# A change to a kernel

A Trainium2 kernel in raw Bass. Each change is traced through the code before it is run; then its result is given, and at the end why.

## The inputs

From the reference program:

~~~python
D_MODEL = 1024
BATCH = 1
SEQ = 256
DEPTH = 2
HEAD_DIM = 64
HEADS_PER_GROUP = 8
DILATION_GROUPS = ((128, 1), (512, 4), (2048, 16))
N_GROUPS = len(DILATION_GROUPS)
ATTN_WIDTH = N_GROUPS * HEADS_PER_GROUP * HEAD_DIM
ATTN_OUT_WIDTH = HEADS_PER_GROUP * HEAD_DIM
CONV_CH = D_MODEL
CONV_WIDTH = 31
D_FF = ((8 * D_MODEL // 3 + 255) // 256) * 256
IN_WIDTH = 3 * ATTN_WIDTH + 2 * CONV_CH + 2 * D_MODEL
ROPE_THETA = 10000.0
Q_BLOCK = 128
EPS = 1e-6
NEG = -1e30
RNN_WIDTH = 1024
RNN_BLOCKS = 16
RNN_CONV = 4
LRU_C = 8.0
NSA_HEADS = 16
NSA_KV_HEADS = 4
GQA_REP = NSA_HEADS // NSA_KV_HEADS
CMP_BLOCK = 32
CMP_STRIDE = 16
CMP_HIDDEN = 128
SLC_BLOCK = 64
SLC_TOPK = 4
WINDOW = 256
Q_CHUNK = 64
FORCE_BONUS = 1.0e4
ROPE_THETA_2 = 500000.0
ROPE_DIM = HEAD_DIM // 4
SC_WIDTH = D_MODEL
SC_CONV = 3
D_FF_2 = 2816
FFN_CONV = 3
NEG_2 = -1e30
AB_SPLITS = (RNN_WIDTH, RNN_WIDTH, NSA_HEADS * HEAD_DIM) + (NSA_KV_HEADS * HEAD_DIM,) * 6 + (3 * NSA_HEADS,)
def setup_inputs(seed=0):
    out = dict(first_inputs(seed))
    for name, value in second_inputs(seed + 1).items():
        if name != "x":
            out[name + "_2"] = value
    return out
def setup_inputs(seed=0):
    import zlib
    import numpy as np
    out = dict(_drawn_inputs(seed))
    spreads = {}
    factors = {'ffn1_norm': 2.679,
     'mix_norm': 3.199,
     'q_norm': 8.0,
     'k_norm': 8.0,
     'conv_ln_g': 2.694,
     'ffn2_norm': 3.201,
     'norm_ffn_post_2': 3.105,
     'lru_b_r_2': 8.0,
     'lru_b_i_2': 8.0,
     'cmp_pe_k_2': 45.493,
     'cmp_pe_v_2': 8.0,
     'sc_conv_b_2': 6.031,
     'ffn_conv_b_2': 3.492}
    for name, (base, spread) in spreads.items():
        noise = np.random.default_rng([zlib.crc32(name.encode()), seed]).standard_normal(out[name].shape)
        drawn = base * np.exp(spread * noise) if base else spread * noise
        out[name] = __import__('jax').numpy.asarray(drawn.astype(out[name].dtype))
    for name, factor in factors.items():
        out[name] = (out[name] * factor).astype(out[name].dtype)
    return out
~~~

## The kernel

This version passes the check below. Parts that the changes do not touch are left out, as marked.

~~~python
import math
from contextlib import ExitStack
import numpy as np
import concourse.bass as bass
from concourse import mybir
ALU = mybir.AluOpType
ACT = mybir.ActivationFunctionType
F32 = mybir.dt.float32
F32R = mybir.dt.float32r
X_AXIS = mybir.AxisListType.X
P = 128
D_MODEL = 1024
SEQ = 256
DEPTH = 2
KT = D_MODEL // P
TT = SEQ // P
D_FF = 2816
FT = D_FF // P
HD = 64
GROUPS = 3
GH = 8
GT = GH * HD // P
QT = GROUPS * GT
# ... lines 24 to 27 left out
NSA_HEADS = 16
NSA_KV = 4
# ... lines 30 to 39 left out
MOD_PARTS = 6
RAW = 6
MOD_BUF = 2
# ... lines 43 to 48 left out
class Count:
    def __init__(self):
        self.count, self.now, self.per, self.before = {}, None, {}, {}
    def next(self, sem, k=1):
        self.count[sem.name] = n = self.count.get(sem.name, 0) + k
        return n if self.now is None else self.now * self.per[sem.name] + n
    def last(self, sem):
        return self.count[sem.name]
    def skip(self, sem, k):
        self.count[sem.name] = self.count.get(sem.name, 0) + k
    def turn(self, i, per):
        self.now, self.per = i, {sem.name: k for sem, k in per}
        self.before = {name: self.count.get(name, 0) for name in self.per}
# ... lines 62 to 67 left out
def vector_columns():
    at, n = {}, 0
    for l in range(DEPTH):
        for name, width in (("ffn1_norm", KT), ("mix_norm", KT), ("ffn2_norm", KT), ("final_norm", KT),
                            ("b_in", 2 * QT + 4 * KT), ("q_gain", GROUPS), ("q_gain_swapped", GROUPS),
                            ("k_gain", GROUPS), ("k_gain_swapped", GROUPS), ("conv_w", KT * CONV_TAPS),
                            ("conv_b", KT), ("conv_ln_g", KT), ("conv_ln_b", KT), ("b_conv_proj", KT),
                            ("mod_b", MOD_PARTS * KT), ("mix_pre", KT), ("mix_post", KT), ("ffn_pre", KT),
# ... lines 76 to 79 left out
                        ("lam", KT), ("sc_conv_w", KT * SHORT_TAPS), ("sc_conv_b", KT), ("pe_k", CMP_BLOCK // 2),
                        ("pe_v", CMP_BLOCK // 2), ("wk2", P), ("wv2", HD)):
        at[name, 0] = n
        n += width
    return at, n
# ... lines 85 to 91 stand in the diff
                      ("cmp0", N_CMP), ("cmp1", N_CMP), ("seen0", 1), ("seen1", 1),
                      ("own_rep", NSA_REP)):
    TABLES[_name] = (N_TAB, _width)
    N_TAB += _width
NORM_TAB = P + 2
def residue_order():
    return np.arange(SEQ).reshape(SEQ // 4, 2, 2).transpose(1, 0, 2).reshape(-1)
def shape_tables():
    t = {}
    eye = np.eye(P, dtype=np.float64)
    t["identity"] = eye
    t["mean_all"] = np.full((P, P), 1.0 / D_MODEL)
    head = np.kron(np.eye(P // HD), np.ones((HD, HD)))
    t["mean_head"] = head / HD
    def rotation(half):
        r = np.zeros((HD, HD))
        for d in range(half):
            r[d + half, d] = -1.0
# ... lines 110 to 116 stand in the diff
        pick[par] = 1.0
        t[f"dup{par}"] = np.kron(pick, np.concatenate([np.eye(HD)] * 2, 1))
        t[f"rotdup{par}"] = np.kron(pick, np.concatenate([rot16] * 2, 1))
    pos = np.arange(SEQ, dtype=np.float32)
    inv = np.float32(10000.0) ** (-np.arange(0, HD, 2, dtype=np.float32) / np.float32(HD))
# ... lines 122 to 128 stand in the diff
    c, s = np.ones((HD, SEQ)), np.zeros((HD, SEQ))
    c[:2 * half] = np.tile(np.cos(ang).T, (2, 1))
    s[:2 * half] = np.tile(np.sin(ang).T, (2, 1))
    t["cos16"], t["sin16"] = np.tile(c, (2, 1)), np.tile(s, (2, 1))
    for q in range(TT):
        i = order[q * P:(q + 1) * P][:, None]
        own = order[q * P:(q + 1) * P][None, :]
        blocks = []
        for (window, dil), keys in zip(((128, 1), (512, 4), (2048, 16)), (order[None, :], own, own)):
            ok = ((i - keys) % dil == 0) & (np.abs(i - keys) // dil <= window // (2 * dil))
            blocks.append(np.where(ok, 0.0, NEG))
        t[f"mask{q}"] = np.concatenate(blocks, 1)
# ... lines 141 to 145 left out
    t["own_rep"] = np.kron(np.eye(NSA_REP), np.ones((CMP_ROOM, 1)))
    t["one"] = np.ones((P, 1))
    t["eps"] = np.full((P, 1), EPS)
    return np.concatenate([t[n] for n in TABLES], 1).astype(np.float32)
def build(nc, x_in, weights, vecs_in, tables_in, bv_in, mod_in, out):
    with ExitStack() as ctx:
        def sb(name, *shape, dt=F32):
            return ctx.enter_context(nc.sbuf_tensor(name, [P, *shape], dt))
        def sem(name):
            return ctx.enter_context(nc.semaphore(name))
# ... lines 156 to 174 left out
        mod_room = sb("mod_w_buf", MOD_BUF + 2, TILE)
        mod_w, mod_sum = mod_room[:, 0:MOD_BUF], mod_room[:, MOD_BUF:]
        modv = sb("modv", DEPTH, MOD_PARTS, KT)
# ... lines 178 to 198 left out
        qf = take(QT, SEQ)
        kf = take(QT, SEQ)
        vt = take(TT, QT * P)
        gates = take(2 * KT, SEQ)
        z_buf = take(2, 2 * SEQ)
# ... lines 204 to 209 stand in the diff
        head_roots = nmax[:, TT * GH:TT * GH + 8 * TT].rearrange("p (b k) -> p b k", b=2)
        used[0] = 0
        zk = take(2, 2 * SEQ)
        kcs = take(2, NSA_KV, SEQ)
        xpad = take(KT, RNN_TAPS - 1 + SEQ)
# ... lines 215 to 221 left out
        it = take(KT, SEQ)
# ... lines 223 to 246 left out
        bank = [ctx.enter_context(nc.psum_tensor(f"bank{i}", [P, 512], F32)) for i in range(8)]
        UP = 4
        def half(b, k):
            return bank[b][:, k * SEQ:(k + 1) * SEQ]
        def two(ap):
            return ap.rearrange("p (a b) -> p a b", a=2)
        def tab(name):
            at, width = TABLES[name]
            return tabs[:, at:at + width]
        def vec(name, l, k=0, width=1):
            at = VEC[name, l] + k
            return vecs[:, at:at + width]
# ... lines 259 to 262 left out
        def compression_operand(kind):
            name = ("pe_k", "pe_v")[kind]
            for t in range(2):
                at = t * (HALF_BLOCK + P)
                pe = vec(name, 0, t * HALF_BLOCK, HALF_BLOCK)
# ... lines 268 to 292 left out
        hid_ready = sem("hidden_tile_ready")
        down_full = sem("down_bank_full")
        v_bias_full = sem("v_bias_loaded")
        high_ready = sem("high_part_ready")
        h_high = sem("normed_tile_high_part_ready")
        hm_full = sem("head_mean_in_psum")
# ... lines 299 to 306 stand in the diff
        cmean_full = sem("conv_mean_in_psum")
        centred = sem("conv_centred")
        csq_ready = sem("conv_squares_ready")
        cvar_full = sem("conv_variance_in_psum")
        croot = sem("conv_root_ready")
        cnorm = sem("conv_normed")
# ... lines 313 to 341 left out
        mod_w_full = [sem(f"mod_weight_full{i}") for i in range(MOD_BUF)]
        mod_w_used = sem("mod_weight_used")
# ... lines 344 to 378 left out
        def _(sp):
# ... lines 380 to 393 left out
            for n in range(whole * RAW, N_TILES):
                sp.wait_ge(lo_ready[n % SPLIT], (n - RAW) // SPLIT + 1)
                sp.dma_start(w_raw[:, n % RAW, :], weights[n]).then_inc(w_full[n % RAW], 16)
            sp.wait_ge(out_ready, w.next(out_ready))
            sp.dma_start(out, x[:, :, :]).then_inc(out_done, 16)
# ... lines 399 to 408 stand in the diff
            state = {"tile": 0, "pair": 0, "mod": 0, "release": False}
            owed = [None, None]
            pe.wait_ge(x_loaded, w.next(x_loaded, 32))
            def mm(o, lhs, rhs, start=True, stop=True, sig=None, share=False):
                ins = pe.matmul(o, lhs, rhs, start=start, stop=stop, skip_group_check=share)
                if sig is not None:
                    ins.then_inc(sig, 1)
                elif state["release"]:
                    ins.then_inc(w_used, 1)
                    state["release"] = False
                return ins
# ... lines 420 to 427 left out
            def product(o, n, k, hi, lo, first, last, sig=None, share=False):
                at = slice(k * P, k * P + P)
                mm(o, w_hi[:, n, at], hi, first, False, share=share)
                mm(o, w_hi[:, n, at], lo, False, False, share=share)
                mm(o, w_lo[:, n, at], hi, False, last, sig, share)
# ... lines 433 to 439 left out
            def column(o, each=None, sig=None, order=range(KT), hi=h_hi, lo=h_lo):
                n = slot()
                for k, kt in enumerate(order):
                    if each is not None:
                        pe.wait_ge(each, w.next(each))
                    product(o, n, kt, hi[:, kt, :], lo[:, kt, :], k == 0, k == KT - 1,
                            sig if k == KT - 1 else None)
                slot_done()
            def normed_pair(b):
                tiles = [slot(), slot()]
                for c, n in enumerate(tiles):
                    for kt in range(KT):
# ... lines 452 to 454 left out
                        mm(half(b, c), w_hi[:, n, at], h_hi[:, kt, :], (c, kt) == (0, 0), False, share=True)
                        mm(half(b, c), w_lo[:, n, at], h_hi[:, kt, :], False, False, share=True)
                for c, n in enumerate(tiles):
                    for kt in range(KT):
                        if c == 0:
                            pe.wait_ge(h_ready, w.next(h_ready))
                        mm(half(b, c), w_hi[:, n, kt * P:kt * P + P], h_lo[:, kt, :], False, kt == KT - 1,
                           pair_full if c and kt == KT - 1 else None, share=True)
                    slot_done()
            def column_pair(each=None, frees="pair", order=range(KT), between=None):
# ... lines 465 to 468 left out
                column(half(b, 0), each, order=order)
                if between is not None:
                    between()
                column(half(b, 1), sig=pair_full, order=order)
            def mean_squares():
                for kt in range(KT):
                    pe.wait_ge(sq_ready, w.next(sq_ready))
                    mm(half(6, 0), tab("mean_all"), work[:, kt, :], kt == 0, kt == KT - 1,
# ... lines 477 to 501 left out
            def token_product(o, tok, kt, n, at, first, last, sig=None):
                mm(o, h_hi[:, kt, tok], w_hi[:, n, at], first, False, share=True)
                mm(o, h_lo[:, kt, tok], w_hi[:, n, at], False, False, share=True)
                mm(o, h_hi[:, kt, tok], w_lo[:, n, at], False, last, sig, share=True)
# ... lines 506 to 525 left out
            def turn(o, src, sig=None):
                ins = pe.transpose(o, src, tab("identity"))
                if sig is not None:
                    ins.then_inc(sig, 1)
            def first_mixer(l):
                if l == 0:
                    pe.wait_ge(tabs_loaded, w.next(tabs_loaded, 16))
                for m in range(KT):
                    column_pair(h_ready if m == 0 else None)
                def qk_stats(i):
# ... lines 536 to 549 stand in the diff
                        pe.wait_ge(qk_ready, w.next(qk_ready))
                    for c in range(2):
                        for qt in range(TT):
                            for par in range(2):
                                at = (c * TT + qt) * 2 + par
                                mm(bank[6][par * HD:(par + 1) * HD, (c * TT + qt) * P:(c * TT + qt + 1) * P],
                                   head_roots[:, i % 2, at:at + 1].broadcast_to([P, HD]), tab("identity"),
                                   sig=spread_full if (c, qt, par) == (1, TT - 1, 1) else None)
                for i in range(QT):
# ... lines 559 to 561 left out
                for i in range(QT // 2):
                    token_pair()
                    if i == 0:
                        spread_roots(QT - 2)
                        qk_stats(QT - 1)
# ... lines 567 to 573 stand in the diff
                    if u >= 2:
                        pe.wait_ge(smax, w.next(smax))
                    for g in range(GROUPS):
                        k0, k1 = (0, SEQ) if g == 0 else (qt * P, (qt + 1) * P)
                        at = 0 if g == 0 else SEQ + (g - 1) * P
                        mm(bank[u % 2][:, at:at + k1 - k0],
                           qf[p0:p0 + HD, g * GT + hd // 2, qt * P:(qt + 1) * P],
                           kf[p0:p0 + HD, g * GT + hd // 2, k0:k1], sig=sc_full if g == GROUPS - 1 else None)
# ... lines 582 to 586 left out
                def values(u):
                    hd, qt = u // TT, u % TT
                    pe.wait_ge(pt_ready, w.next(pt_ready))
                    for b, (tt, g) in enumerate(((0, 0), (1, 0), (qt, 1), (qt, 2))):
                        mm(bank[6 + qt][:, hd * HD:(hd + 1) * HD], probs_t[:, u % 2, b * P:(b + 1) * P],
# ... lines 592 to 594 left out
                for u in range(units + 2):
                    if u < units:
                        scores(u)
                    if u < UNIT_GATES:
                        if u % 2 == 0:
                            gate_bank = pair_bank()
                        column(half(gate_bank, u % 2), sig=pair_full if u % 2 else None)
# ... lines 602 to 614 left out
                for kt in range(KT):
                    mm(half(6, 0), tab("mean_all"), conv[:, kt, :], kt == 0, kt == KT - 1,
                       cmean_full if kt == KT - 1 else None)
                pe.wait_ge(ya_ready, w.next(ya_ready))
                for i in range(KT // 2):
# ... lines 620 to 626 left out
                    if i == 1:
                        pe.wait_ge(csq_ready, w.next(csq_ready))
                        for kt in range(KT):
                            mm(half(6, 1), tab("mean_all"), work[:, kt, :], kt == 0, kt == KT - 1,
                               cvar_full if kt == KT - 1 else None)
                column_pair(csplit, order=list(range(GT, KT)) + list(range(GT)))
                for i in range(1, KT // 2):
                    column_pair(order=list(range(GT, KT)) + list(range(GT)))
                for i in range(KT // 2):
                    column_pair(gmix_ready if i == 0 else None, res_pair)
            def mod_cols():
                part = state["mod"]
                state["mod"] += 1
                pe.wait_ge(mod_w_used, KT * (part + 1))
                release, state["release"] = state["release"], False
                for m in range(KT):
                    mm(bank[7][:, m:m + 1], mod_sum[:, part % 2, m * P:(m + 1) * P], tab("one"),
                       sig=mod_col_full if m == KT - 1 else None)
                state["release"] = release
            def recurrent_nsa_mixer():
# ... lines 647 to 650 left out
                for kind in range(2):
                    for g in range(NSA_KV):
                        mm(half(2 * kind + g // 2, g % 2), tab(f"dup{g % 2}"),
                           zk[:, kind, (g // 2) * SEQ:(g // 2 + 1) * SEQ],
                           sig=kdup_full if g == NSA_KV - 1 else None)
                column_pair()
                column_pair()
                def q_rotated(i):
                    if i >= 2:
                        pe.wait_ge(qrot_free, w.next(qrot_free))
                    mm(bank[6 + i % 2][:, :], tab("rot16"), qn[:, 2 * i:2 * i + 2, :].rearrange("p a b -> p (a b)"),
                       sig=qrot_full)
                def k_rotated(kind):
                    for g in range(NSA_KV):
                        src = zk[:, kind, (g // 2) * SEQ:(g // 2 + 1) * SEQ]
                        mm(half(g // 2, g % 2), tab(f"dup{g % 2}"), src)
                        mm(half(2 + g // 2, g % 2), tab(f"rotdup{g % 2}"), src,
                           sig=kr_full if g == NSA_KV - 1 else None)
# ... lines 669 to 711 left out
                mm(bank[6][:, 0:NSA_KV * N_CMP], vec("wk2", 0, 0, P), hk)
                pe.wait_ge(hrep_ready, w.next(hrep_ready))
                for g in range(NSA_KV):
                    mm(bank[6][:, HD + g * HD:HD + (g + 1) * HD], hrep[:, g].rearrange("p a b -> p (a b)"),
                       vec("wv2", 0, 0, HD), sig=cmp_full if g == NSA_KV - 1 else None)
# ... lines 717 to 720 left out
                for qt in range(TT):
                    for par in range(2):
                        for k in range(NSA_HEADS // 2):
                            hd = 2 * k + par
                            g, p0 = hd // NSA_REP, HD * par
                            mm(bank[par][:, k * CMP_ROOM:k * CMP_ROOM + N_CMP], q_half(qn, hd, qt),
                               kcmp[p0:p0 + HD, g * N_CMP:(g + 1) * N_CMP],
                               sig=cs_full if (par, k) == (1, NSA_HEADS // 2 - 1) else None)
# ... lines 729 to 737 left out
                    for g in range(NSA_KV):
                        mm(half(6 + g // 2, g % 2), pct[:, g * P:(g + 1) * P],
                           v4[:, g].rearrange("p a b -> p (a b)"), sig=co_full if g == NSA_KV - 1 else None)
                pe.wait_ge(co_free, w.next(co_free))
                def scores(u):
# ... lines 743 to 746 left out
                    for br in range(2):
                        mm(bank[u % 2][:, br * length:(br + 1) * length], q_half(qr, hd, qt),
                           kr[p0:p0 + HD, br, hd // NSA_REP, 0:length], sig=sc_full if br else None)
# ... lines 750 to 755 left out
                def values(u):
# ... lines 757 to 762 left out
                    for br in range(2):
                        for kt in range(qt + 1):
                            at = (r * 2 + br) * HD
                            mm(bank[6 + lot % 2][:, at:at + HD],
# ... lines 767 to 800 left out
            for l in range(DEPTH):
# ... lines 802 to 810 left out
            for l in range(DEPTH):
# ... lines 812 to 817 left out
            assert state["mod"] == DEPTH * MOD_PARTS
            assert state["tile"] == N_TILES, (state["tile"], N_TILES)
        @block.scalar
        def _(act):
# ... lines 822 to 824 left out
            def first_vectors():
                act_f(c_act[:, :], vec("c", 0, 0, KT), ACT.Silu).then_inc(c_ready, 1)
# ... lines 827 to 836 left out
            def next_pair(tiles=2, wait=True):
# ... lines 838 to 841 left out
                else:
                    w.skip(pair_full, 1)
# ... lines 844 to 846 left out
            def squares(src, ready):
# ... lines 848 to 852 left out
                act_f(rinv[:, :], half(6, 0), ACT.Sqrt, bias=tab("eps")).then_inc(root_ready, 1)
            def norm(ready, shift):
                squares(x, ready)
                for kt in range(KT):
                    act.wait_ge(scaled, w.next(scaled))
                    act_f(h_hi[:, kt, :], work[:, kt, :], ACT.Identity,
                          bias=shift[:, kt:kt + 1] if shift is not None else 0.0).then_inc(h_high, 1)
                w.skip(h_ready, KT)
# ... lines 861 to 898 left out
            def first_mixer(l):
# ... lines 900 to 902 left out
                for m in range(KT):
                    b, _ = next_pair()
                    act_f(gate_a[:, m % 2, :], half(b, 1), ACT.Sigmoid,
                          bias=vec("b_in", l, KT + m)).then_inc(gate_ready, 1)
                    high_parts(state["tile"] + 2)
                def head_root(i):
                    act.wait_ge(hm_full, w.next(hm_full))
                    act_f(head_roots[:, i % 2, :], bank[2][:, 4 * TT * (i % 2):4 * TT * (i % 2 + 1)], ACT.Sqrt,
                          bias=tab("eps")).then_inc(hm_root, 1)
                for i in range(QT):
                    b, free = next_pair()
                    if i >= 1:
                        head_root(i - 1)
                    high_parts(state["tile"] + 2)
                    if i >= 2:
# ... lines 918 to 924 stand in the diff
                for i in range(QT // 2):
                    next_pair(wait=False)
                    if i == 0:
                        head_root(QT - 1)
                high_parts(state["tile"] + 2)
                def exponential(u):
                    act_f(probs[:, u % 2, :], scores_s[:, u % 2, :], ACT.Exp, bias=nmax[:, u:u + 1], scale=-1.0,
                          accum_out=rsum[:, u:u + 1]).then_inc(p_ready, 1)
                def gate_columns(u):
# ... lines 934 to 937 left out
                    if u % 2:
                        b, free = next_pair(0)
                        for c in range(2):
                            ins = act_f(gates[:, u - 1 + c, :], half(b, c), ACT.Identity,
                                        bias=vec("b_in", l, 2 * KT + 2 * QT + u - 1 + c))
                        ins.then_inc(free, 1)
                def gate_pair(i):
                    b, free = next_pair()
                    for c in range(2):
                        ins = act_f(gates[:, 2 * i + c, :], half(b, c), ACT.Sigmoid,
                                    bias=vec("b_in", l, 2 * KT + 2 * QT + 2 * i + c))
                    ins.then_inc(free, 1)
                def conv_silu(kt):
                    act.wait_ge(cnorm, w.next(cnorm))
                    act_f(work[:, kt, :].rearrange("p (h a l) -> p h a l", h=2, l=2),
                          conv[:, kt, :].rearrange("p (a h l) -> p h a l", h=2, l=2), ACT.Silu,
                          scale=vec("conv_ln_g", l, kt), bias=vec("conv_ln_b", l, kt)).then_inc(csilu, 1)
# ... lines 955 to 964 left out
                for i in range(KT // 2):
# ... lines 966 to 969 left out
                    if i == 1:
                        act.wait_ge(cvar_full, w.next(cvar_full))
                        act_f(rinv[:, :], half(6, 1), ACT.Sqrt, bias=tab("eps")).then_inc(croot, 1)
# ... lines 973 to 989 left out
            def recurrent_nsa_mixer():
# ... lines 991 to 995 left out
                for i in range(4):
                    b, free = next_pair()
                    act_f(qn[:, 2 * i:2 * i + 2, :], two(bank[b][:, :]), ACT.Copy).then_inc(free, 1)
# ... lines 999 to 1007 left out
                for m in range(KT):
# ... lines 1009 to 1011 left out
                    act_f(th[:, m, :], half(b, 0), ACT.Sigmoid, bias=vec("b_r", 0, m)).then_inc(act_link, 1)
                    act_f(it[:, m, :], half(b, 1), ACT.Sigmoid, bias=vec("b_i", 0, m)).then_inc(free, 1)
# ... lines 1014 to 1021 left out
                act_f(glog, two(bank[b][:, :])[:, :, 0:3 * NSA_HEADS], ACT.Sigmoid).then_inc(free, 1)
# ... lines 1023 to 1029 left out
                act_f(vsw[:, 0, :, :], two(bank[b][:, :]), ACT.Copy).then_inc(free, 1)
# ... lines 1031 to 1036 left out
                act_f(vsw[:, 1, :, :], two(bank[b][:, :]), ACT.Copy).then_inc(free, 1)
# ... lines 1038 to 1044 left out
                def gelu_input(i, func=ACT.Copy):
                    b, free = next_pair()
                    act_f(gg[:, 2 * i:2 * i + 2, :], two(bank[b][:, :]), func).then_inc(free, 1)
# ... lines 1048 to 1057 left out
                for kind in range(2):
                    at = kind * SEQ + (N_CMP + 1) * NSA_KV
                    ins = act_f(hb[:, kind:kind + 1], bank[3][:, at:at + 1], ACT.Identity,
                                bias=tiny[:, 6, kind:kind + 1])
                ins.then_inc(act_link, 1)
                act.wait_ge(act_link, w.next(act_link))
                for kind, o, ready in ((0, hk, hk_ready), (1, hv, hv_ready)):
                    at = kind * SEQ + NSA_KV
                    src = bank[3][:, at:at + NSA_KV * N_CMP].rearrange("p (n g) -> p g n", g=NSA_KV)
                    act_f(o.rearrange("p (g n) -> p g n", g=NSA_KV), src, ACT.Gelu_apprx_tanh,
                          bias=hb[:, kind:kind + 1]).then_inc(ready, 1)
# ... lines 1069 to 1077 left out
                def exponentials(u):
                    length = (u // NSA_HEADS + 1) * P
                    for br in range(2):
                        k = 2 * u + br
                        ins = act_f(p2[:, u % 2, br * length:(br + 1) * length],
                                    s2[:, u % 2, br * length:(br + 1) * length], ACT.Exp, bias=nmax[:, k:k + 1],
                                    scale=-1.0, accum_out=rsum[:, k:k + 1])
                    ins.then_inc(p_ready, 1)
                def rnn_columns(u):
# ... lines 1087 to 1090 left out
                    if u in RNN_UNITS:
# ... lines 1092 to 1094 left out
                        if k % 2:
                            b, free = next_pair(0)
                            act_f(yrnn_out[:, k - 1:k + 1, :], two(bank[b][:, :]), ACT.Copy).then_inc(free, 1)
# ... lines 1098 to 1115 left out
            for l in range(DEPTH):
# ... lines 1117 to 1133 left out
            for l in range(DEPTH):
                act.wait_ge(mod_ready, w.next(mod_ready, MOD_PARTS))
# ... lines 1136 to 1142 left out
        def _(dve):
# ... lines 1144 to 1146 left out
            def first_vectors():
                lam = vec("lam", 0, 0, KT)
# ... lines 1149 to 1185 left out
            def next_pair(tiles=2, wait=True):
# ... lines 1187 to 1189 left out
                else:
                    w.skip(pair_full, 1)
# ... lines 1192 to 1201 left out
            def norm(gain, shift=None):
# ... lines 1203 to 1205 left out
                for kt in range(KT):
                    v.scalar_tensor_tensor(work[:, kt, :], x[:, kt, :], gain[:, kt:kt + 1], rinv[:, :],
# ... lines 1208 to 1210 left out
            def final_norm(l):
                gain = vec("final_norm", l, 0, KT)
# ... lines 1213 to 1215 left out
                for kt in range(KT):
                    o = x if l == 0 else work
                    ins = v.scalar_tensor_tensor(o[:, kt, :], x[:, kt, :], gain[:, kt:kt + 1], rinv[:, :],
# ... lines 1219 to 1221 left out
            def split_low(raw, done):
                for kt in range(KT):
                    if kt % 2 == 0:
                        dve.wait_ge(high_ready, w.next(high_ready))
                    v.tensor_tensor(h_lo[:, kt, :], raw[:, kt, :], h_hi[:, kt, :].bitcast(F32), ALU.subtract
                                    ).then_inc(done, 1)
            def add_normed(gain, done):
# ... lines 1229 to 1231 left out
                for kt in range(KT):
                    ins = v.scalar_tensor_tensor(work[:, kt, :], y[:, kt, :], gain[:, kt:kt + 1], rinv[:, :],
# ... lines 1234 to 1236 left out
                for kt in range(0, KT, 2):
                    ins = v.tensor_tensor(x[:, kt:kt + 2, :], x[:, kt:kt + 2, :], work[:, kt:kt + 2, :], ALU.add)
                    if done is x_ready or kt == KT - 2:
                        ins.then_inc(done, 1)
# ... lines 1241 to 1262 left out
            def ffn_steps(l=None):
# ... lines 1264 to 1292 left out
                w.skip(pair_full, FT)
                state["pair"] += FT
                for b in range(4):
                    dve.wait_ge(down_full, w.next(down_full))
                    if l is None:
                        v.scalar_tensor_tensor(x[:, 2 * b:2 * b + 2, :], two(bank[b][:, :]), 0.5,
                                               x[:, 2 * b:2 * b + 2, :], ALU.mult, ALU.add).then_inc(x_ready, 1)
                    else:
                        v.tensor_copy(y[:, 2 * b:2 * b + 2, :], two(bank[b][:, :])).then_inc(y_down, 1)
            def depthwise(taps, src, dst, weight, bias):
                for m0 in range(0, KT, 2):
                    v.memset(tiny[:, 7, :], 0.0).then_inc(dve_link, 1)
                    dve.wait_ge(dve_link, w.next(dve_link))
                    for k in range(taps):
                        for m in (m0, m0 + 1):
# ... lines 1308 to 1311 left out
                            if k == 0:
                                ins = v.tensor_scalar(dst[:, m, :], src[:, m, k:k + SEQ], tap, bias(m),
# ... lines 1314 to 1320 left out
            def first_mixer(l):
                if l == 0:
                    dve.wait_ge(tabs_loaded, w.next(tabs_loaded, 16))
                norm(vec("mix_norm", l, 0, KT))
                v.memset(upad[:, :, 0:CONV_PAD], 0.0)
                v.memset(upad[:, :, CONV_PAD + SEQ:], 0.0)
                steps = depthwise(CONV_TAPS, upad, conv, lambda m, k: vec("conv_w", l, m * CONV_TAPS + k),
                                  lambda m: vec("conv_b", l, m))
# ... lines 1329 to 1331 left out
                for m in range(KT):
# ... lines 1333 to 1335 left out
                    for r in range(2):
                        at = slice(r * P, (r + 1) * P)
                        ins = v.scalar_tensor_tensor(
                            tokens[:, r], half(b, 0)[:, at].rearrange("p (a l) -> p a l", l=2), vec("b_in", l, m),
# ... lines 1340 to 1348 left out
                def q_or_k(i):
                    gain, g = "q" if i < QT // 2 else "k", (2 * i % QT) // GT
                    z, t2, root = z_buf[:, i % 2, :], sq_buf[:, i % 2, :], head_roots[:, i % 2, :]
                    dve.wait_ge(hm_root, w.next(hm_root))
                    v.reciprocal(root, root).then_inc(head_recip, 1)
# ... lines 1354 to 1361 stand in the diff
                    dve.wait_ge(dve_link, w.next(dve_link))
                    v.tensor_tensor(z, z, t2, ALU.add).then_inc(dve_link, 1)
                def scale_heads(i):
                    dst, t0 = (qf if i < QT // 2 else kf), 2 * i % QT
                    dve.wait_ge(dve_link, w.next(dve_link))
                    dve.wait_ge(spread_full, w.next(spread_full))
                    v.tensor_tensor(dst[:, t0:t0 + 2, :], two(bank[6][:, :]), two(z_buf[:, i % 2, :]), ALU.mult
                                    ).then_inc(qk_ready, 1)
                w.skip(pair_full, QT)
                state["pair"] += QT
                advance()
                for i in range(QT):
# ... lines 1374 to 1377 left out
                for i in range(QT // 2):
                    b, free = next_pair(2 if i else 0)
                    v.tensor_tensor(vt[:, :, i * SEQ:(i + 1) * SEQ], two(bank[b][:, :]),
# ... lines 1381 to 1384 left out
                    if i == 1:
                        scale_heads(QT - 1)
                for u in range(units):
                    dve.wait_ge(sc_full, w.next(sc_full))
                    qt = u % TT
                    v.tensor_tensor_reduce(scores_s[:, u % 2, :], bank[u % 2][:, :], tab(f"mask{qt}"), -SCALE, -4.0 * NEG,
# ... lines 1391 to 1394 left out
                w.skip(pair_full, UNIT_GATES // 2)
# ... lines 1396 to 1426 left out
                for i in range(KT // 2):
                    b, free = next_pair(1)
                    v.tensor_tensor(gmix[:, 2 * i:2 * i + 2, :], two(bank[b][:, :]), gates[:, 2 * i:2 * i + 2, :],
# ... lines 1430 to 1441 left out
                for i in range(KT // 2):
                    b, free = next_pair()
                    t = sq_buf[:, i % 2, :]
                    for c in range(2):
                        m = 2 * i + c
                        ins = v.scalar_tensor_tensor(t[:, c * SEQ:(c + 1) * SEQ], half(b, c), vec("b_conv_proj", l, m),
# ... lines 1448 to 1452 left out
                    v.tensor_tensor(gmix[:, 2 * i:2 * i + 2, :], gmix[:, 2 * i:2 * i + 2, :], two(t), ALU.add
                                    ).then_inc(gmix_sum, 1)
                split_low(gmix, gmix_ready)
                for i in range(KT // 2):
                    b, _ = next_pair()
                    v.tensor_tensor(x[:, 2 * i:2 * i + 2, :], two(bank[b][:, :]), x[:, 2 * i:2 * i + 2, :], ALU.add
                                    ).then_inc(res_pair, 1)
            def mod_tiles(count):
                for _ in range(count):
# ... lines 1462 to 1466 left out
                    else:
                        dve.wait_ge(mod_w_used, n)
                    dve.wait_ge(mod_w_full[n % MOD_BUF], w.next(mod_w_full[n % MOD_BUF], 16))
                    o, src, c = mod_sum[:, part % 2, :], mod_w[:, n % MOD_BUF, :], c_act[:, kt:kt + 1]
# ... lines 1471 to 1474 left out
                    ins.then_inc(mod_w_used, 1)
            def mod_vector():
                l, part = divmod(state["part"], MOD_PARTS)
# ... lines 1478 to 1481 left out
                v.tensor_tensor(o, bank[7][:, 0:KT], vec("mod_b", l, part * KT, KT), ALU.add
                                ).then_inc(dve_link if name else mod_ready, 1)
                if name:
                    dve.wait_ge(dve_link, w.next(dve_link))
                    v.scalar_tensor_tensor(o, o, 1.0, vec(name, l, 0, KT), ALU.add, ALU.mult).then_inc(mod_ready, 1)
            def recurrent_nsa_mixer():
# ... lines 1488 to 1490 left out
                def xr_pair(i):
                    b, free = next_pair()
                    v.tensor_copy(xpad[:, 2 * i:2 * i + 2, RNN_TAPS - 1:], two(bank[b][:, :])).then_inc(free, 1)
                xr_pair(0)
                xr_pair(1)
                for kind in range(2):
                    dve.wait_ge(kdup_full, w.next(kdup_full))
                    for b in range(2):
                        src = two(bank[2 * kind + b][:, :])
# ... lines 1500 to 1504 left out
                steps = depthwise(RNN_TAPS, xpad, xc, lambda m, k: vec("rnn_conv_w", 0, m * RNN_TAPS + k),
                                  lambda m: vec("rnn_conv_b", 0, m))
                def rotate_q(i):
                    dve.wait_ge(qrot_full, w.next(qrot_full))
                    t = two(rtmp[:, i % 2, :])
                    v.tensor_tensor(t, two(bank[6 + i % 2][:, :]), rows(tab("sin16"), 2), ALU.mult).then_inc(qrot_free, 1)
                    v.tensor_tensor(qr[:, 2 * i:2 * i + 2, :], qn[:, 2 * i:2 * i + 2, :], rows(tab("cos16"), 2),
# ... lines 1512 to 1530 left out
                def rotate_k(kind):
                    dve.wait_ge(kr_full, w.next(kr_full))
                    for b in range(2):
                        t = two(rtmp[:, b, :])
                        o = kr[:, kind, 2 * b:2 * b + 2, :]
                        v.tensor_tensor(t, two(bank[2 + b][:, :]), rows(tab("sin16"), 2), ALU.mult)
                        v.tensor_tensor(o, two(bank[b][:, :]), rows(tab("cos16"), 2), ALU.mult).then_inc(dve_link, 1)
# ... lines 1538 to 1596 left out
                for g in range(NSA_KV):
                    src = bank[6][:, HD + g * HD:HD + (g + 1) * HD]
                    ins = v.tensor_tensor(v4[:, g], rows(src, NSA_REP), cols(tab("own_rep"), HD), ALU.mult)
                ins.then_inc(cmp_ready, 1)
                for qt in range(TT):
                    dve.wait_ge(cs_full, w.next(cs_full))
                    by_parity = scc.rearrange("p (h par) n -> p par h n", par=2)
                    for par in range(2):
                        src = bank[par][:, 0:NSA_HEADS // 2 * CMP_ROOM].rearrange(
                            "p (h n) -> p h n", n=CMP_ROOM)[:, :, 0:N_CMP]
                        ins = v.scalar_tensor_tensor(by_parity[:, par], src, SCALE,
                                                     rows(tab(f"cmp{qt}"), NSA_HEADS // 2), ALU.mult, ALU.add)
# ... lines 1609 to 1622 left out
                    v.scalar_tensor_tensor(rc, rc, tab(f"seen{qt}"), gate, ALU.mult, ALU.mult).then_inc(dve_link, 1)
# ... lines 1624 to 1653 left out
                for u in range(nsa_units):
# ... lines 1655 to 1658 left out
                    for br in range(2):
                        v.tensor_tensor_reduce(s[:, br], bank[u % 2][:, br * length:(br + 1) * length],
                                               tab(f"causal{qt}"), -SCALE, -4.0 * NEG, ALU.add, ALU.min,
# ... lines 1662 to 1678 left out
                w.skip(pair_full, KT // 2)
# ... lines 1680 to 1688 left out
                for i in range(KT // 2):
                    b, _ = next_pair()
                    v.tensor_tensor(y[:, 2 * i:2 * i + 2, :], two(bank[b][:, :]), yrnn_out[:, 2 * i:2 * i + 2, :],
                                    ALU.add).then_inc(y_pair, 1)
                state["pair"] += 1
            def short_conv_mixer():
# ... lines 1695 to 1700 left out
                steps = depthwise(SHORT_TAPS, vpad, vconv, lambda m, k: vec("sc_conv_w", 0, m * SHORT_TAPS + k),
                                  lambda m: vec("sc_conv_b", 0, m))
                next(steps)
                for i in range(KT // 2):
# ... lines 1705 to 1707 left out
                    v.tensor_tensor(vconv[:, 2 * i:2 * i + 2, :], vconv[:, 2 * i:2 * i + 2, :], two(bank[b][:, :]),
                                    ALU.mult).then_inc(vc_sum, 1)
                split_low(vconv, bgv_ready)
                for i in range(KT // 2):
                    b, _ = next_pair()
                    v.tensor_copy(y[:, 2 * i:2 * i + 2, :], two(bank[b][:, :])).then_inc(y_pair, 1)
            dve.wait_ge(x_loaded, w.next(x_loaded, 32))
            dve.wait_ge(vecs_loaded, w.next(vecs_loaded, 16))
            for l in range(DEPTH):
                norm(vec("ffn1_norm", l, 0, KT))
# ... lines 1718 to 1722 left out
                norm(vec("ffn2_norm", l, 0, KT))
# ... lines 1724 to 1726 left out
            for l in range(DEPTH):
                dve.wait_ge(mod_ready, w.next(mod_ready, MOD_PARTS))
# ... lines 1729 to 1736 left out
                add_normed(modv[:, l, 5, :], x_ready if l < DEPTH - 1 else out_ready)
# ... lines 1738 to 1743 left out
def weight_tiles(a):
# ... lines 1745 to 1754 left out
    for l in range(DEPTH):
# ... lines 1756 to 1758 left out
        qk = 2 * QT * P
        v1 = 3 * QT * P
# ... lines 1761 to 1771 left out
    for l in range(DEPTH):
# ... lines 1773 to 1808 left out
    return np.concatenate(lots)
def vector_table(a):
# ... lines 1811 to 1813 left out
    def columns(v):
        return v.reshape(-1, P).T
# ... lines 1816 to 1818 left out
    for l in range(DEPTH):
# ... lines 1820 to 1822 left out
        b = columns(a["b_in"][l])
        v1 = 3 * QT
        put("b_in", l, np.concatenate([b[:, v1:v1 + 2 * KT], b[:, :2 * QT], b[:, v1 + 2 * KT:]], 1))
        for name in ("q", "k"):
            g = a[name + "_norm"][l]
            swapped = g.reshape(GROUPS, 2, HD // 2)[:, ::-1].reshape(GROUPS, HD)
            put(name + "_gain", l, np.concatenate([g, g], 1).T)
            put(name + "_gain_swapped", l, np.concatenate([swapped, swapped], 1).T)
# ... lines 1831 to 1845 left out
    put("pe_k", 0, a["cmp_pe_k_2"][0].reshape(CMP_BLOCK // 2, P).T)
    put("pe_v", 0, a["cmp_pe_v_2"][0].reshape(CMP_BLOCK // 2, P).T)
    put("wk2", 0, np.concatenate([a["cmp_wk2_2"][0]] * 2, 1))
    put("wv2", 0, a["cmp_wv2_2"][0])
    return t
def kernel(**inputs):
# ... lines 1852 to 1854 left out
    v0 = 2 * QT * P
    v_bias = a["b_in"][:, v0:v0 + QT * P]
    arrays = {
        "x_fm": a["x"][0].T[:, residue_order()].reshape(KT, P, SEQ).transpose(1, 0, 2),
# ... lines 1859 to 1861 left out
        "v_bias": np.broadcast_to(v_bias[:, None, :], (DEPTH, P, QT * P)),
        "mod_w": a["mod_w_2"].reshape(DEPTH, KT, P, MOD_PARTS, TILE).transpose(0, 3, 1, 2, 4).reshape(-1, P, TILE),
# ... lines 1864 to 1870 left out
    return result.transpose(1, 0, 2).reshape(D_MODEL, SEQ).T.reshape(1, SEQ, D_MODEL)
~~~

## The check

Each version is built for the chip and then run in the instruction-level simulator with its race detector on. The run must end, and the outputs must be finite and agree with the reference within bounds. A version can fail by a data race, a semaphore race, a deadlock, NaN or inf, wrong values, a read of memory that it has not written, or a refusal by the build. The simulator fills memory that was never written with NaN and refuses most reads of bytes that still belong to an earlier tile.

## Change 1, to the kernel above

~~~diff
--- before.py
+++ after.py
@@ -85,7 +85,7 @@
 VEC, N_VEC = vector_columns()
 TABLES, N_TAB = {}, 0
 for _name, _width in (("mean_all", P), ("one", 1), ("eps", 1),
-                      ("identity", P), ("mean_head", P), ("rot", P), ("rot16", P),
+                      ("identity", P), ("mean_head", P), ("rot16", P),
                       ("dup0", P), ("dup1", P), ("rotdup0", P), ("rotdup1", P),
                       ("cos", SEQ), ("sin", SEQ), ("cos16", SEQ), ("sin16", SEQ),
                       ("mask0", 4 * P), ("mask1", 4 * P), ("causal0", P), ("causal1", 2 * P),
@@ -110,7 +110,6 @@
             r[d, d + half] = 1.0
         return r
     rot, rot16 = rotation(HD // 2), rotation(HD // 8)
-    t["rot"] = np.kron(np.eye(2), rot)
     t["rot16"] = np.kron(np.eye(2), rot16)
     for par in range(2):
         pick = np.zeros((2, 1))
@@ -122,7 +121,7 @@
     ang = (pos[:, None] * inv[None, :]).astype(np.float32).astype(np.float64)
     order = residue_order()
     t["cos"] = np.tile(np.cos(ang).T, (4, 1))[:, order]
-    t["sin"] = np.tile(np.sin(ang).T, (4, 1))[:, order]
+    t["sin"] = np.tile(np.concatenate([-np.sin(ang).T, np.sin(ang).T]), (2, 1))[:, order]
     half = HD // 8
     inv = np.power(np.float32(500000.0), -np.arange(half, dtype=np.float32) / np.float32(half))
     ang = (pos[:, None] * inv[None, :]).astype(np.float32).astype(np.float64)
@@ -204,6 +203,7 @@
         sq_buf = take(2, 2 * SEQ)
         root_buf = take(2, 2 * SEQ)
         v_bias = work_row[:, 0:QT * P]
+        z_swapped = mod_sum[:, 0, :].rearrange("p (a b) -> p a b", a=2)
         probs, scores_s, probs_t = sq_buf, root_buf, z_buf
         y_tm = kf[:, 0:GT, :].rearrange("p a b -> p (a b)").rearrange("p (a b) -> p a b", a=TT)
         gmix = qf[:, 0:KT, :]
@@ -299,8 +299,9 @@
         hm_root = sem("head_root_ready")
         head_recip = sem("head_reciprocal_root_ready")
         spread_full = sem("head_roots_spread_in_psum")
-        rot_full = sem("rotated_in_psum")
-        rot_free = sem("rotation_bank_free")
+        z_ready = sem("projected_heads_ready")
+        halves_full = [sem(f"swapped_halves_full{i}") for i in range(2)]
+        rot_free = sem("swapped_halves_taken")
         qk_ready = sem("q_or_k_pair_ready")
         conv_link = sem("conv_tap_added")
         conv_ready = sem("convolution_ready")
@@ -399,10 +400,24 @@
             sp.wait_ge(out_done, w.next(out_done, 16))
         @block.gpsimd
         def _(pool):
-            for n in range(DEPTH * MOD_PARTS * KT):
-                if n >= MOD_BUF:
-                    pool.wait_ge(mod_w_used, n - MOD_BUF + 1)
-                pool.dma_start(mod_w[:, n % MOD_BUF, :], mod_in[n]).then_inc(mod_w_full[n % MOD_BUF], 16)
+            half_head = HD // 2
+            per_ffn = MOD_PARTS * KT // 2
+            for stage in range(2 * DEPTH):
+                for n in range(stage * per_ffn, (stage + 1) * per_ffn):
+                    if n >= MOD_BUF:
+                        pool.wait_ge(mod_w_used, n - MOD_BUF + 1)
+                    pool.dma_start(mod_w[:, n % MOD_BUF, :], mod_in[n]).then_inc(mod_w_full[n % MOD_BUF], 16)
+                if stage % 2:
+                    continue
+                for i in range(QT):
+                    done = stage // 2 * QT + i
+                    pool.wait_ge(z_ready, done + 1)
+                    if done >= 2:
+                        pool.wait_ge(rot_free, done - 1)
+                    for q in range(4):
+                        to, fro = q * half_head, (q ^ 1) * half_head
+                        pool.dma_start(z_swapped[to:to + half_head, i % 2, :], z_buf[fro:fro + half_head, i % 2, :]
+                                       ).then_inc(halves_full[i % 2], 16)
         @block.tensor
         def _(pe):
             w = Count()
@@ -536,14 +551,11 @@
                     k = i % 2
                     pe.wait_ge(owed[k], w.next(owed[k]))
                     owed[k] = None
-                    if i >= 1:
-                        pe.wait_ge(rot_free, w.next(rot_free))
                     for c in range(2):
                         for qt in range(TT):
                             at = 4 * TT * (i % 2) + (c * TT + qt) * 2
                             mm(bank[2][:, at:at + 2], sq_buf[:, i % 2, c * SEQ + qt * P:c * SEQ + (qt + 1) * P],
                                tab("mean_head")[:, 0:P:HD], sig=hm_full if (c, qt) == (1, TT - 1) else None)
-                    mm(bank[7][:, :], tab("rot"), z_buf[:, i % 2, :], sig=rot_full)
                 def spread_roots(i):
                     pe.wait_ge(head_recip, w.next(head_recip))
                     if i >= 1:
@@ -567,7 +579,6 @@
                     if i == 1:
                         spread_roots(QT - 1)
                 pe.wait_ge(qk_ready, w.next(qk_ready))
-                w.skip(rot_free, 1)
                 def scores(u):
                     hd, qt = u // TT, u % TT
                     p0 = HD * (hd % 2)
@@ -918,7 +929,10 @@
                         act.wait_ge(qk_ready, w.next(qk_ready))
                     for c in range(2):
                         bias = vec("b_in", l, 2 * KT + 2 * i + c)
-                        act_f(z_buf[:, i % 2, c * SEQ:(c + 1) * SEQ], half(b, c), ACT.Identity, bias=bias)
+                        ins = act_f(z_buf[:, i % 2, c * SEQ:(c + 1) * SEQ], half(b, c), ACT.Identity, bias=bias)
+                    ins.then_inc(z_ready, 1)
+                    for c in range(2):
+                        bias = vec("b_in", l, 2 * KT + 2 * i + c)
                         ins = act_f(sq_buf[:, i % 2, c * SEQ:(c + 1) * SEQ], half(b, c), ACT.Square, bias=bias)
                     ins.then_inc(free, 1)
                 w.skip(qk_ready, 2)
@@ -1354,8 +1368,8 @@
                     if i >= 1:
                         scale_heads(i - 1)
                     low_parts(state["tile"] + 2)
-                    dve.wait_ge(rot_full, w.next(rot_full))
-                    v.scalar_tensor_tensor(two(t2), two(bank[7][:, :]), vec(gain + "_gain_swapped", l, g),
+                    dve.wait_ge(halves_full[i % 2], w.next(halves_full[i % 2], 64))
+                    v.scalar_tensor_tensor(two(t2), two(z_swapped[:, i % 2, :]), vec(gain + "_gain_swapped", l, g),
                                            rows(tab("sin"), 2), ALU.mult, ALU.mult).then_inc(rot_free, 1)
                     v.scalar_tensor_tensor(two(z), two(z), vec(gain + "_gain", l, g), rows(tab("cos"), 2),
                                            ALU.mult, ALU.mult).then_inc(dve_link, 1)
~~~

### Trace

1. Hunks in order.
 - Table list: "rot" leaves TABLES.
 - shape_tables: t["rot"] goes, and t["sin"] gains a sign on each first half.
 - Buffers: z_swapped is a [P, 2, 512] view of mod_sum slot 0.
 - Semaphores: z_ready and two halves_full arrive, rot_full goes, rot_free stays.
 - Pool: mod_w loads split in four stages, with QT swap steps of four DMAs after stages 0 and 2.
 - PE qk_stats: loses the rot_free wait and the matmul into bank 7. A later skip of rot_free goes too.
 - ACT: writes both halves of z, increments z_ready, then writes the squares.
 - DVE: waits halves_full by 64 and reads z_swapped instead of bank 7.

2. Numbers. GT = 8*64/128 = 4, QT = 12, KT = 8. `mod_sum[:, part % 2, m * P:(m + 1) * P]` for m up to 7 needs a width of 1024, so a=2 gives rows of 512, the width of a z_buf row. `two(z_swapped[:, i % 2, :])` is [P, 2, 256], the shape of two(t2). The view adds no bytes, and mod_room is made before it.

3. Is the rotation equal? Old: out = rot.T @ z with r[d+32, d] = -1 and r[d, d+32] = 1, so out[d] = -z[d+32] and out[d+32] = z[d]. New: q=0 copies partitions 32..63 to 0..31, q=1 copies 0..31 to 32..63, and q=2 and q=3 do the same for the second head. The sin table has 32 rows of -sin, 32 of +sin, tiled twice: 128 rows. Products agree, since the gain is applied per destination row as before. The cosine is unchanged. Printed code uses tab("sin") only here and uses rot16 elsewhere. NORM_TAB covers mean_all, one and eps, which still come first.

4. Operands. The DVE instruction has z_swapped and sin as SBUF inputs, both starting at partition 0, and the gain column too, so the different-quadrant warning in the Trainium skill (VectorE) does not arise. The DMAs are SBUF to SBUF, dim 0 of 32 partitions, one contiguous row each, no cast, on the Pool queue: legal.

5. Do the semaphore values match? Pool for done=0 issues four DMAs, 64 on halves_full[0]; DVE waits 64. done=1 uses halves_full[1]. done=2 waits `rot_free, done - 1` = 1, which DVE raises after its read for 0. Only then can halves_full[0] rise past 64, so no two steps share a semaphore in flight. Middle: done=6 waits rot_free 5, raised by the read for 4, its slot's last user. Layer 1: done=12 waits z_ready 13 and rot_free 11; DVE's counter on halves_full[0] asks 448, which is 7*64. Last: done=23 waits z_ready 24 and rot_free 22. Each wait is for the full multiple, as the DMA page requires.

6. Does z_buf stay intact while DMAs read it? The increment is on ACT's second Identity, and ACT is strict FIFO, so both halves are written. DVE's in-place `v.scalar_tensor_tensor(two(z), two(z), ...` comes after its halves_full wait, so the DMAs have landed. ACT rewrites the slot at i+2 after `act.wait_ge(qk_ready` for i, which DVE raises in scale_heads(i), later still. DVE's first read of z was ordered by rot_full; the chain z_ready, DMA, halves_full replaces that.

7. What else did the dropped PE wait on rot_free order? Bank 2 is the candidate: qk_stats(i) writes 8 columns at 8*(i%2), while ACT's head_root(i-1) reads the other 8 of the same bank. A collision would be a fault even on disjoint columns. ACT's loop at trip i runs `if i >= 1: head_root(i - 1)` first, then z and the squares, with `ins.then_inc(free, 1)` last. PE's `pe.wait_ge(owed[k]` precedes the bank 2 matmuls. Trip 1: free for 1 follows head_root(0). Trip 11: free for 11 follows head_root(10). The set of owed is left out, but this wait is also what sq_buf needs. Bank 2 is covered by the surviving wait.

8. sq_buf: t2 overwrites sq_buf[i%2] which PE reads for the statistics. DVE first waits hm_root, which ACT raises after hm_full, raised by the last matmul. Matmuls complete in order, so the reads are done. head_roots: ACT writes slot i at head_root(i), after the previous trip's qk_ready wait for i-2, which followed spread_full for i-2. No rot_free was needed.

9. Bank 7: nothing in q/k writes it now. Its next writer is values with qt=1, behind pt_ready, long after DVE's mod_vector read if that lies in the ffn. That read's order no longer meets a matmul earlier in the mixer, which only lengthens the gap.

10. Does z_swapped collide with mod_sum slot 0? Stage 0 loads tiles 0..23, parts 0, 1, 2; part 2 lies in slot 0. PE's mod_cols for part 2 reads it after mod_w_used 24. If that call sits in ffn1, then PE's later pair_full, ACT's z and z_ready order the swap DMA behind it. DVE's own writes precede the mixer norm, whose h_lo feeds those matmuls. Stage 1 begins with part 3 in slot 1, and part 4 reaches slot 0 after DVE itself has read z_swapped for i=11. Stage 2 is parts 6, 7, 8: the same parities. The calls of mod_tiles and mod_cols are left out; 96 tiles over four ffns is 24 each, and `assert state["mod"] == DEPTH * MOD_PARTS` fixes only the total.

11. Can Pool block? It reaches the swaps after tile 23, whose wait is mod_w_used 22, met in ffn1 under that pacing. Tile 24 is issued once swap 11 has gone, before ffn2. A cycle within the mixer: z(i) needs qk_ready(i-2), the swap needs z(i) and rot_free(i-2), and DVE has done both before waiting on halves_full(i). scale_heads(i-1) waits on spread_full, which PE raises without rot_free. No cycle appears; a DVE mod tile 24 before the mixer would make one, and no printed line shows one.

12. Weighing. Values, counts and shapes agree. The riskiest new access is the Pool DMA into mod_sum slot 0, closed by `pool.wait_ge(z_ready, done + 1)` provided part 2's and part 8's columns are taken in the ffn before the mixer. The lost bank 2 guard is closed by owed and ACT's order. The forecast is a pass, with the unseen mod pacing as the remaining doubt.

Verdict before the run: it passes the check (chance of passing: 83 in 100).

### Result

The version passed the check. It also gave the right result on a Trainium2 chip.

## Why change 1 passed

A near version failed with a semaphore race:

~~~text
SemaphoreRace: Pool (I-184) increments semaphore 141:swapped_halves_full from 64 to 80 and is not ordered after DVE (I-15567)'s wait for it >= 64, which can be met by Pool (I-179) (incremented it to 16), Pool (I-180) (incremented it to 32), Pool (I-181) (incremented it to 48), Pool (I-182) (incremented it to 64) and also by Pool (I-180) (incremented it to 32), Pool (I-181) (incremented it to 48), Pool (I-182) (incremented it to 64) and this update: on hardware the wait may pass after either.
~~~

From that version to this one:

~~~diff
--- before.py
+++ after.py
@@ -301,5 +301,5 @@
         spread_full = sem("head_roots_spread_in_psum")
         z_ready = sem("projected_heads_ready")
-        halves_full = sem("swapped_halves_full")
+        halves_full = [sem(f"swapped_halves_full{i}") for i in range(2)]
         rot_free = sem("swapped_halves_taken")
         qk_ready = sem("q_or_k_pair_ready")
@@ -418,5 +418,5 @@
                         to, fro = q * half_head, (q ^ 1) * half_head
                         pool.dma_start(z_swapped[to:to + half_head, i % 2, :], z_buf[fro:fro + half_head, i % 2, :]
-                                       ).then_inc(halves_full, 16)
+                                       ).then_inc(halves_full[i % 2], 16)
         @block.tensor
         def _(pe):
@@ -1369,5 +1369,5 @@
                         scale_heads(i - 1)
                     low_parts(state["tile"] + 2)
-                    dve.wait_ge(halves_full, w.next(halves_full, 64))
+                    dve.wait_ge(halves_full[i % 2], w.next(halves_full[i % 2], 64))
                     v.scalar_tensor_tensor(two(t2), two(z_swapped[:, i % 2, :]), vec(gain + "_gain_swapped", l, g),
                                            rows(tab("sin"), 2), ALU.mult, ALU.mult).then_inc(rot_free, 1)
~~~

The easiest place to break was the completion count of the swap DMAs. Each step of the Pool loop issues four DMAs of 16, so 64 per step, and `if done >= 2: pool.wait_ge(rot_free, done - 1)` lets two steps be in flight at once. With the semaphore chosen by `halves_full[i % 2]`, step i+2 is the next to raise the semaphore of step i, and its rot_free wait needs DVE's read for i, which follows DVE's wait. No foreign increment can therefore help meet that wait.

The near version had one `halves_full`. There, step 1 waits only z_ready, so its first DMA could complete among those of step 0. The message shows this: the wait for >= 64 can be met by I-179 to I-182, or by I-180, I-181, I-182 and the update by I-184. In the second case I-179, one quarter of the swap, may not have landed; that I-184 is the first DMA of step 1 is likely, since the message does not name the step. The message shows the fault for this wait, and the Trainium skill's DMA page gives the cure used here: one semaphore per in-flight slot, not one per stream. The three differing places are the declaration, the increment and the wait.

The trace in hindsight. The forecast was right. Step 5 decided it: 64 per step, and `rot_free` at done - 1 before a semaphore is reused; recounted, done=12 asks 6*64+64 = 448 and rot_free 11, done=23 asks rot_free 22. Step 3's signs and step 7's bank 2 order also recount. Steps 10 and 11 rested on the left-out calls of mod_tiles and mod_cols, and step 7 partly on the left-out setting of owed; step 9 left the place of mod_vector open. The simulator pass settles those doubts for the checker: no race on mod_sum slot 0 and no deadlock with Pool was reported. For the chip, the stated result is right values on a run there.

To carry over. When a matmul's result is replaced by several DMAs into a double-buffered slot, check that each slot has its own completion semaphore, or that the next step's increments are ordered after the wait or after the increments it counts, and that the wait before reusing the slot is met only after the consumer has waited for the full count.
